# A change to a kernel

A Trainium2 kernel in raw Bass. Each change is traced through the code before it is run; then its result is given, and at the end why.

## The inputs

From the reference program:

~~~python
D_MODEL = 1024
BATCH = 1
SEQ = 512
DEPTH = 1
CHUNK = 64
N_LEFT_CHUNKS = 8
BAND = (N_LEFT_CHUNKS + 1) * CHUNK
A_HEADS = 8
A_HEAD_DIM = 64
A_WIDTH = A_HEADS * A_HEAD_DIM
REL_CLIP = 256
B_HEADS = 8
B_HEAD_DIM = 64
B_WIDTH = B_HEADS * B_HEAD_DIM
IDX_HEADS = 8
IDX_DIM = 32
TOPK_MAX = 256
Q_BLOCK = 128
ROPE_THETA = 500000.0
ROT_DIM_B = B_HEAD_DIM // 4
ROT_DIM_IDX = IDX_DIM // 4
EPS = 1e-6
NEG = -1e30
SPLIT_SIZES = (
    A_WIDTH, A_WIDTH, A_WIDTH, A_WIDTH,
    B_WIDTH, B_HEAD_DIM, B_HEAD_DIM, B_WIDTH,
    IDX_HEADS * IDX_DIM, IDX_DIM, IDX_HEADS,
    D_MODEL, D_MODEL,
)
IN_WIDTH = sum(SPLIT_SIZES)
DEPTH_2 = 2
N_MIXERS = 2
N_A_LAYERS = (DEPTH_2 + 1) // 2
N_B_LAYERS = DEPTH_2 // 2
HG_HEADS = 6
HG_KDIM = 128
HG_VDIM = 128
HG_CHUNK = 64
HG_F = HG_HEADS * HG_KDIM
HG_V = HG_HEADS * HG_VDIM
MLA_HEADS = 6
MLA_Q_LORA = 384
MLA_KV_LORA = 256
MLA_NOPE = 128
MLA_ROPE = 64
MLA_QK = MLA_NOPE + MLA_ROPE
MLA_VDIM = 128
ROPE_THETA_2 = 10000.0
MIX_W = 768
def setup_inputs(seed=0):
    out = dict(first_inputs(seed))
    for name, value in second_inputs(seed + 1).items():
        if name != "x":
            out[name + "_2"] = value
    return out
def setup_inputs(seed=0):
    import zlib
    import numpy as np
    out = dict(_drawn_inputs(seed))
    spreads = {}
    factors = {'norm_gain': 3.452,
     'b_merge': 8.0,
     'rel_bias': 5.569,
     'mix_norm_g_2': 3.402,
     'ffn_norm_g_2': 2.84,
     'mem_norm_g_2': 8.0,
     'mem_q_norm_g_2': 8.0,
     'mem_k_norm_g_2': 8.0,
     'conv_b_2': 2.913,
     'hg_lb_logits_2': 2.902,
     'hg_out_norm_g_2': 4.622,
     'mla_qa_norm_g_2': 8.0,
     'mla_kva_norm_g_2': 8.0,
     'mla_q_norm_g_2': 8.0,
     'mla_k_norm_g_2': 8.0}
    for name, (base, spread) in spreads.items():
        noise = np.random.default_rng([zlib.crc32(name.encode()), seed]).standard_normal(out[name].shape)
        drawn = base * np.exp(spread * noise) if base else spread * noise
        out[name] = __import__('jax').numpy.asarray(drawn.astype(out[name].dtype))
    for name, factor in factors.items():
        out[name] = (out[name] * factor).astype(out[name].dtype)
    return out
~~~

## The kernel

This version passes the check below. Parts that the changes do not touch are left out, as marked.

~~~python
import itertools
from contextlib import ExitStack
import numpy as np
import concourse.bass as bass
from concourse import mybir
F32 = mybir.dt.float32
F32R = mybir.dt.float32r
I32 = mybir.dt.int32
I8 = mybir.dt.int8
ALU = mybir.AluOpType
ACT = mybir.ActivationFunctionType
P = 128
TOK = 512
# ... lines 14 to 22 left out
DH = 64
NHEAD = 8
IDXH = 8
IDXD = 32
# ... lines 27 to 31 left out
RING = 4
SPLIT = 2
SLAB = 1024
# ... lines 35 to 46 left out
        self.slabs, self.banks, self.kts, self.empties = slabs, banks, kts, empties
# ... lines 48 to 50 left out
def plan_stream():
    jobs, emptied, place, before, n, u, at_ = {}, [], [], [], 0, 0, 0
    count = {"act": 0, "dve": 0}
    latest = {}
    def add(name, nslab, nbank, kts, who, among=(0, 1, 2, 3)):
# ... lines 56 to 58 left out
        for _ in range(nbank):
# ... lines 60 to 62 left out
            at_ = at_ % len(among) + 1
# ... lines 64 to 77 left out
    at_ = 0
    for k in range(KD):
        add(f"za{k}", 1, 1, KD, "act", (2, 4))
    at_ = 0
# ... lines 82 to 99 left out
    at_ = 0
# ... lines 101 to 104 left out
    at_ = 0
# ... lines 106 to 129 left out
    at_ = 0
    add("uv1", 1, NT, 2, "act", (4, 3, 0, 1))
    at_ = 0
    ffn(1)
    return jobs, emptied, place, before, n
JOBS, EMPTIED, PLACE, BEFORE, NSLAB = plan_stream()
# ... lines 136 to 156 left out
HEADS, GROUPS = plan_heads()
# ... lines 158 to 174 left out
def build(nc, stream, xt_in, memt_in, pars, convp, consts, rope_tabs, toep, masks8, resets, cz_in, pos_in, out):
    with ExitStack() as ctx:
        BASE = 16512
        KB = 1024
        def at(name, shape, kb, dt=F32):
            return nc.alloc_sbuf_tensor_at(name, shape, dt, offset=BASE + int(kb * KB))
        def bank(name):
            return ctx.enter_context(nc.psum_tensor(name, [P, TOK], F32))
        def sem(name):
            return ctx.enter_context(nc.semaphore(name))
# ... lines 185 to 187 left out
        RAW = at("RAW", [P, RING, SLAB], 48)
        WH = at("WH", [P, SPLIT, SLAB], 64, F32R)
        WL = at("WL", [P, SPLIT, SLAB], 72, F32R)
        CONST = at("CONST", [P, 7, P], 80)
        IDENT, ONES, BONES, ROTB, ROTI, ROTM, CHB = (CONST[:, i, :] for i in range(7))
# ... lines 193 to 201 left out
        TMP = at("TMP", [P, 2, TOK], 110)
        ST = at("ST", [P, 32], 114)
        NR = at("NR", [P, NT, 1], 114.25)
        HR = at("HR", [P, 2, 24, 1], 114.375)
        KS = at("KS", [P, 1, NT], 114.625)
        MX8 = at("MX8", [P, 8], 114.75)
        A0 = 115
        QA = at("QA", [P, 4, TOK], A0 + 0)
# ... lines 210 to 215 left out
        IQ = at("IQ", [P, 2, TOK], A0 + 48)
        IK = at("IK", [P, TOK], A0 + 52)
        COSI = at("COSI", [P, TOK], A0 + 54)
        SINI = at("SINI", [P, TOK], A0 + 56)
        KBT = at("KBT", [P, TOK], A0 + 58)
        COSB = at("COSB", [P, TOK], A0 + 60)
        SINB = at("SINB", [P, TOK], A0 + 62)
        VB = at("VB", [P, NT, DH], A0 + 64)
        IW = at("IW", [P, NT, IDXH], A0 + 65)
# ... lines 225 to 230 stand in the diff
        YBH = at("YBH", [P, 4, TOK], A0 + 24, F32R)
        MH = at("MH", [P, KD, TOK], A0 + 32, F32R)
        ML = at("ML", [P, KD, TOK], A0 + 48, F32R)
# ... lines 234 to 241 left out
        YH = at("YH", [P, KD, TOK], A0 + 0, F32R)
        YL = at("YL", [P, KD, TOK], A0 + 16, F32R)
        HB = at("HB", [P, HG, TOK], A0 + 0)
# ... lines 245 to 249 left out
        MSK = at("MSK", [P, 7 * DH + P], A0 + 72, I8)
        MSKI = at("MSKI", [P, 7 * DH + P], A0 + 76, I32)
# ... lines 252 to 260 left out
        QN = at("QN", [P, MLH, TOK], A0 + 0)
        KN = at("KN", [P, MLH, TOK], A0 + 16)
        QR = at("QR", [P, 3, TOK], A0 + 32)
# ... lines 264 to 268 left out
        ANG = at("ANG", [P, 3, TOK], A0 + 0)
# ... lines 270 to 275 left out
        COSM = at("COSM", [P, TOK], A0 + 80)
        SINM = at("SINM", [P, TOK], A0 + 82)
        POSI = at("POSI", [P, TOK], A0 + 84, I32)
        KPR = at("KPR", [P, TOK], A0 + 60)
        YLM = at("YLM", [P, 2, TOK], A0 + 68, F32R)
        HALF = [slice(0, DH), slice(DH, P)]
        def keys_and_queries(h, m):
            return bass.AP(tensor=HKQ[:, h, :].tensor, offset=TOK * h,
                           ap=[[2 * HG * TOK, P], [2 * m, TOK // (2 * m)], [HG * TOK + m, 2], [1, m]])
        DBS = ctx.enter_context(nc.psum_tensor("DB", [P, 4, TOK], F32))
        SC = [bank(f"SC{i}") for i in range(2)]
# ... lines 287 to 293 stand in the diff
        SUMS_AT = {"mk": (SC[0], 0), "qm0": (SC[0], 16), "hoa": (TB, 16), "hob": (TB, 32), "hoc": (TB, 40),
                   "qm1": (OB, 12), "qn": (SC[0], 28), "kn": (SC[0], 52)}
        KN0 = HEADS["kn0"][1][0]
        def square_at(idx):
# ... lines 298 to 310 left out
        raw_in = [sem(f"raw_in{i}") for i in range(RING)]
        hi_done = sem("hi_done")
        lo_done = sem("lo_done")
# ... lines 314 to 316 left out
        act_emptied = sem("act_emptied")
# ... lines 318 to 351 left out
        vb_turned = sem("vb_turned")
# ... lines 353 to 357 left out
        sum_made = sem("sum_made")
        x_back = sem("x_back")
        squared = sem("squared")
        scaled = sem("scaled")
# ... lines 362 to 367 stand in the diff
        iacc_done = sem("iacc_done")
        qk_done = sem("qk_done")
        bm_done = sem("bm_done")
        exp_done = sem("exp_done")
# ... lines 372 to 403 left out
        dve_chain = sem("dve_chain")
# ... lines 405 to 413 left out
        OUT2 = (OB, DB[3])
        EX = (DB[2], DB[3])
        HOUT = (OB[:, :], OB[:, :], DB[0], SC[0][:, :], SC[1][:, :], OB[:, :])
        MOUT = ((OB, OB), (TB, TB))
# ... lines 418 to 422 left out
        def flipped(s):
            if s["kind"] == "m0":
                return TB[:, :].rearrange("p (e w) -> p e w", e=2), PT[:, 0, :].rearrange("p (e w) -> p e w", e=2)
# ... lines 426 to 450 left out
        def steps_m(l):
            q = QM if l == 0 else QM1
            for p in range(2):
                for i in range(NT):
                    for e in range(2):
                        r = slice(DH * e, DH * e + DH)
                        h = 2 * p + e
                        c = 8 * p + 2 * i + e
                        yield dict(rq=RQM[:, c:c + 1], both=RQM[:, c - e:c - e + 2], qk=[(q[r, p, P * i:P * i + P], MKT[l][r, p, :])], w=MEM,
                                   bias=CZ[:, 0:MEM],
                                   v=[MVT[l][:, s, DH * h:DH * h + DH] for s in range(2)],
                                   bank=MOUT[l][p], o=MOUT[l][p][r, P * i:P * i + P], first=(i == 0 and e == 0), last=(i == NT - 1 and e == 1),
                                   kind=f"m{l}", grp=p)
        def steps_l():
            for j in range(0, MLH, 2):
                for i in range(NT):
                    for e in range(2):
# ... lines 468 to 470 left out
                        yield dict(rq=HR[:, GROUPS["qn"][0] % 2, c, :],
                                   both=HR[:, GROUPS["qn"][0] % 2, c - e:c - e + 2, 0], qk=[(QN[:, h, P * i:P * i + P], KN[:, h, 0:w]),
                                       (QR[r, h // 2, P * i:P * i + P], KR[r, h // 2, 0:w])], w=w,
                                   bias=CZ[:, TOK - w:TOK],
                                   v=[MV[:, s, P * h:P * h + P] for s in range(i + 1)],
                                   bank=OUT2[e], o=OUT2[e][:, P * i:P * i + P], first=(i == 0), last=(i == NT - 1),
# ... lines 477 to 486 left out
        for name, it in (("ab", list(steps_a()) + list(steps_b())), ("m0", list(steps_m(0))),
                         ("lm", list(steps_lm()))):
# ... lines 489 to 506 left out
        def _(sp):
            sp.dma_start(RAW[:, 0, :], stream[0]).then_inc(raw_in[0], 16)
            for k in range(0, KD, 2):
                sp.dma_start(X[:, k, :], xt_in[k]).then_inc(x_in[k], 16)
                if k == 4:
                    sp.dma_start(RAW[:, 1, :], stream[1]).then_inc(raw_in[1], 16)
            sp.dma_start(CONST[:, :, :], consts).then_inc(consts_in, 16)
            for j in range(2, RING):
                sp.dma_start(RAW[:, j, :], stream[j]).then_inc(raw_in[j], 16)
            for i, t in enumerate((COSI, SINI, COSB, SINB)):
# ... lines 517 to 523 stand in the diff
                                 ).then_inc(raw_in[j], 16)
            for n in range(NSLAB // RING * RING, NSLAB):
                sp.wait_ge(lo_done, n - RING + 1)
                sp.dma_start(RAW[:, n % RING, :], stream[n]).then_inc(raw_in[n % RING], 16)
            for m in range(KD):
                sp.wait_ge(dve_emptied, EMPTIED[JOBS[f"dn1{m}"].banks[0]][1])
                sp.dma_start(out[m], X[:, m, :]).then_inc(out_done, 16)
            sp.wait_ge(out_done, 16 * KD)
        @block.gpsimd
        def _(pool):
            def low(j, n):
                s = j % SPLIT
                pool.wait_ge(hi_done, n + 1)
                nc.gpsimd.tensor_tensor(WL[:, s, :], RAW[:, j, :], WH[:, s, :].bitcast(F32),
                                        ALU.subtract).then_inc(lo_done, 1)
            def lows(first, end):
                a, b = -(-first // RING), end // RING
                for n in range(first, a * RING):
                    low(n % RING, n)
                with pool.Fori(a, b) as it:
                    for j in range(RING):
                        low(j, it * RING + j)
                for n in range(b * RING, end):
                    low(n % RING, n)
            def low_in_halves(n):
                a, b = slice(0, SLAB // 2), slice(SLAB // 2, SLAB)
                pool.wait_ge(hi_half, HALVED.index(n) + 1)
                nc.gpsimd.tensor_tensor(WL[:, n % SPLIT, a], RAW[:, n % RING, a], WH[:, n % SPLIT, a].bitcast(F32),
                                        ALU.subtract).then_inc(lo_half, 1)
                pool.wait_ge(hi_done, n + 1)
                nc.gpsimd.tensor_tensor(WL[:, n % SPLIT, b], RAW[:, n % RING, b], WH[:, n % SPLIT, b].bitcast(F32),
                                        ALU.subtract).then_inc(lo_done, 1)
            s0 = JOBS["hg0"].slabs[0]
            nc.gpsimd.memset(QBT[:, :, :], 0.0).then_inc(turn_clear, 1)
# ... lines 558 to 596 left out
        def _(pe):
            mm = nc.tensor.matmul
            def wait_empty(u):
                if BEFORE[u] is not None:
                    who, c = EMPTIED[BEFORE[u]]
                    pe.wait_ge(act_emptied if who == "act" else dve_emptied, c)
# ... lines 603 to 605 left out
            def feature_tiles(name, hi, lo, n=TOK, xready=None, inputs=None):
# ... lines 607 to 610 left out
                for k in range(job.kts):
# ... lines 612 to 615 left out
                    elif k % 8 == 0 or sl in HALVED and k % 8 == 4:
                        pe.wait_ge(lo_done, sl + 1)
# ... lines 618 to 630 left out
            def packed_tiles(name, operands):
# ... lines 632 to 634 left out
                pe.wait_ge(lo_done, sl + 1)
                for a, (hi, lo) in enumerate(operands):
                    wait_empty(job.banks[a])
# ... lines 638 to 650 left out
            def token_tiles(name, hi, lo, n, tiles=NT, xready=None):
                job = JOBS[name]
                per = job.kts // len(job.slabs)
                for j, sl in enumerate(job.slabs):
                    s = sl % SPLIT
                    for kk in range(per):
# ... lines 657 to 659 left out
                        elif kk == (per // 2 if sl in HALVED else 0):
                            pe.wait_ge(lo_done, sl + 1)
                        if xready is not None:
                            pe.wait_ge(xl_done, xready + k + 1)
                        for t in range(tiles):
                            if k == 0:
                                wait_empty(job.banks[t])
# ... lines 667 to 685 left out
            def spread(o, src):
                for t in range(src.shape[-1] // P):
                    last = nc.tensor.transpose(o[:, P * t:P * t + P], src[:, P * t:P * t + P], IDENT)
# ... lines 689 to 695 left out
            def norm_spread(q, n=TOK):
                pe.wait_ge(rs_ready, rooted(q) + 1)
                if q == 3:
                    spread(OB, TMP[:, 0, 0:n]).then_inc(rs_spread, 1)
                else:
                    spread(SC[1], RS[:, 0:n]).then_inc(rs_spread, 1)
            def attention(seg, banks_read, beside=None, pieces=lambda k: 2 * (k >= 2), third=(), turned=()):
# ... lines 703 to 705 left out
                for k in range(n + 3):
                    if k < n:
# ... lines 708 to 714 left out
                        for a in range(len(pair[0]["qk"])):
                            for s in pair:
                                if s["kind"] == "m1" and s is pair[1]:
                                    pe.wait_ge(qk_done, s["g"])
                                last = mm(s["score"][:, 0:s["w"]], *s["qk"][a], start=(a == 0), stop=(a == len(s["qk"]) - 1))
# ... lines 720 to 723 left out
                    if k >= 3:
                        pair = seg[k - 3]
                        pe.wait_ge(pt_done, pair[0]["g"] // 2 + 1)
                        if pair[0]["first"] and pair[1]["left"]:
# ... lines 728 to 730 left out
                        for t in range(nv):
                            for e, s in enumerate(pair):
                                last = mm(s["o"], s["v"][t], pt[:, e, P * t:P * t + P], start=(t == 0), stop=(t == nv - 1))
                        last.then_inc(pv_done, 1)
                    if 2 <= k < n + 2:
# ... lines 736 to 742 left out
                            pe.wait_ge(nrm_done, s["g"] + 1)
                            for t in range(s["w"] // P):
                                last = nc.tensor.transpose(tb[:, e, P * t:P * t + P], PROB[s["g"] % 4][:, P * t:P * t + P], IDENT)
# ... lines 746 to 754 stand in the diff
                q0, names, m, nt = GROUPS[group]
                bank_, c0 = SUMS_AT[group]
                idxs = HEADS[names[a]][1]
                c = c0 + m * nt * a
                o, idx = bank_[:, c:c + m * nt], idxs[part]
                mat = BONES[:, 0:P:DH] if m == 2 else ONES[:, 0:1]
                sq = (TMP[:, int(names[a][2]) % 2, :] if group[:2] == "ho" else square_at(idx))[:, 0:P * nt]
                pe.wait_ge(hs_sq, idx + 1)
                if group == "qn":
                    o = bank_[:, c0 + 8 * (a // 2) + (a % 2) * (part == 0):c0 + 8 * (a // 2) + 8]
                    mat = BONES[:, 0:P:DH] if part else mat
                    sum_cols(o, sq, mat, part == 1 and a == 0, part == 0 and a == MLH - 1, 2).then_inc(hs_ss, 1)
                else:
                    sum_cols(o, sq, mat, part == 0, part == len(idxs) - 1).then_inc(hs_ss, 1)
            def head_spread(name, bank_=None):
# ... lines 770 to 775 left out
                src = HB[:, int(name[2]), :] if group[:2] == "ho" else RH[q % 2]
                if group == "mk":
                    c = slice(MEM * (q % 2), MEM * (q % 2) + MEM)
                    bank_, src = (SC[1], OB)[q // 2][:, c], RH[q // 2][:, c]
                spread(bank_ if bank_ is not None else (SC[1], OB)[q % 2], src[:, 0:n]).then_inc(hs_rb, 1)
            pe.wait_ge(zeros_set, 1)
            for _ in range(5):
                mm(OB[:, :], PT[:, 0, 0:P], PT[:, 0, :], start=True, stop=True)
            feature_job("vbiw", xh, xl, xready=0)
            feature_job("iq0", xh, xl)
            pe.wait_ge(consts_in, 16)
            for k, _ in enumerate(feature_tiles("iq1", xh, xl)):
                if k == 4:
                    norm_sum(0)
                    pe.wait_ge(*emptied("vbiw"))
                    for t in range(NT):
                        last = nc.tensor.transpose(TB[:, 128 * t:128 * t + 72], SQ[0:72, 1, P * t:P * t + P],
                                                   IDENT[0:72, 0:72])
# ... lines 794 to 809 stand in the diff
                        pe.wait_ge(irelu_done, n)
                    for h in range(4):
                        r = slice(IDXD * h, IDXD * h + IDXD)
                        mm(LOGIT[h][:, 0:P * (i + 1)], IQ[r, four, P * i:P * i + P], IK[r, 0:P * (i + 1)],
# ... lines 814 to 821 left out
            pe.wait_ge(*emptied("ka3", dve_emptied))
            pe.wait_ge(*emptied("va"))
            gates = itertools.chain(*(feature_tiles(k, xh, xl) for k in [f"za{k}" for k in range(KD)] + ["zb0"]))
            attention(segments["ab"], [], gates, lambda k: 2 if k < 32 else 1, turned=[emptied("gb3"), (roped, 8)])
# ... lines 826 to 859 left out
            feature_job("qm00", xh, xl, inputs=lambda j: emptied(f"o1_{j}", dve_emptied))
# ... lines 861 to 916 left out
            first, second = (feature_tiles(f"wo0{k}", lambda j: YH[:, WO0[j], :],
                                           lambda j: YL[:, YLSLOT[WO0[j]], :] if WO0[j] < HG else YLM[:, WO0[j] - HG, :],
                                           inputs=output_ready) for k in range(2))
            def output_spread(a):
                pe.wait_ge(*((ho_out, 4), (ho_out, 5), emptied("hg4", dve_emptied), (lv_cp, 59), (lv_cp, 60), (ho_out, 6))[a])
# ... lines 922 to 927 left out
            for h in range(HG):
                tiles = GATE_AT.get(h, [1, 2, 3, 4, 5, 7, 7, 8])
                for l in range(10):
                    if l:
                        level(h, l)
                    if h and l == 6:
                        if h == 1:
                            pe.wait_ge(*emptied("hg0", dve_emptied))
# ... lines 936 to 969 left out
            def tail(l, hi, lo, ni, inputs, jobs=range(KD)):
# ... lines 971 to 982 left out
                with pe.Fori(1, FF // 2) as it:
                    for j in range(4):
                        pe.wait_ge(dve_emptied, it * 4 + (d0 + j))
                        pe.wait_ge(lo_done, it * 4 + (s0 + j + 1))
# ... lines 987 to 997 left out
                with pe.Fori(0, KD // 4) as it:
                    for j in range(4):
                        pe.wait_ge(dve_emptied, it * 4 + (d0 + j))
                        o = DB[j][:, :]
                        for k in range(FF):
                            sl = s0 + 3 * j + k // 8
                            s, c = sl % SPLIT, slice(P * (k % 8), P * (k % 8) + P)
                            if k % 8 == 0:
                                pe.wait_ge(lo_done, it * 12 + (sl + 1))
# ... lines 1007 to 1021 left out
            sum_cols(OB[:, 4:8], SQ[:, 0, :], ONES[:, 0:1]).then_inc(lat_ss, 1)
# ... lines 1023 to 1035 left out
            pe.wait_ge(*emptied("ckv1", dve_emptied))
            packed_job("ukn0", [ckv] * 4)
            pe.wait_ge(lat_acc, 2)
            sum_cols(OB[:, 8:12], PB[:, 0, :], ONES[:, 0:1]).then_inc(lat_ss, 1)
# ... lines 1040 to 1045 left out
            pe.wait_ge(*emptied("cq2", dve_emptied))
# ... lines 1047 to 1077 left out
            pe.wait_ge(roped, 12)
# ... lines 1079 to 1091 left out
        def _(act):
            A = nc.scalar.activation
            split_next = [0]
            def high(n, turn=0, turns=0):
                if n >= SPLIT:
                    act.wait_ge(slab_used, turn * turns + (n - SPLIT + 1))
                act.wait_ge(raw_in[n % RING], turn * (16 * turns // RING) + 16 * (n // RING + 1))
                if n in HALVED:
                    A(WH[:, n % SPLIT, 0:SLAB // 2], RAW[:, n % RING, 0:SLAB // 2], ACT.Copy).then_inc(hi_half, 1)
                    A(WH[:, n % SPLIT, SLAB // 2:], RAW[:, n % RING, SLAB // 2:], ACT.Copy).then_inc(hi_done, 1)
                else:
                    A(WH[:, n % SPLIT, :], RAW[:, n % RING, :], ACT.Copy).then_inc(hi_done, 1)
# ... lines 1104 to 1114 left out
            def evac(name, dst, func=ACT.Copy, t=0, width=TOK, **kw):
                job_ready(name)
                A(dst, DB[JOBS[name].bank(t)][:, 0:width], func, **kw).then_inc(act_emptied, 1)
            def norm_squares(ni, src, ready, n=TOK, tiles=range(KD)):
                for k in tiles:
# ... lines 1120 to 1122 left out
                    A(SQ[:, k % 2, 0:n] if k else PB[:, 0, 0:n], src(k), ACT.Square).then_inc(sq_done, 1)
# ... lines 1124 to 1132 left out
            def late_tile(k, dk, b, gain, final=None):
# ... lines 1134 to 1140 left out
                A(flat(X[:, dk, :]), DB[b][:, :], ACT.Copy).then_inc(x_back, 1)
            def head_square(idx, src, n=TOK):
# ... lines 1143 to 1148 left out
                A(square_at(idx)[:, 0:n], src, ACT.Square).then_inc(hs_sq, 1)
# ... lines 1150 to 1158 left out
            def attention(seg, after=None, ending=None, outputs=False):
                n = len(seg)
                def high_out(pair):
                    for s in pair:
                        if s["last"]:
                            act.wait_ge(pv_done, s["g"] // 2 + 1)
                            A(YH1[:, s["grp"] + 6 * (s["kind"] == "m1"), :], s["bank"][:, :], ACT.Copy).then_inc(o_high, 1)
                for k in range(n + 1):
# ... lines 1167 to 1178 left out
                    if k >= 1:
# ... lines 1180 to 1184 left out
                        A(pt, tb, ACT.Copy).then_inc(pt_done, 1)
# ... lines 1186 to 1206 left out
            A(SQ[0:72, 1, :], DB[JOBS["vbiw"].bank()][0:72, :], ACT.Copy).then_inc(act_emptied, 1)
            norm_std(0)
            evac("iq0", IQ[:, 0, :])
            act.wait_ge(lb_e, 1)
            A(LBC[:, 0:18], LBC[:, 0:18], ACT.Exp).then_inc(lb_e, 1)
            act.wait_ge(vb_turned, 1)
            turned = TB[:, :].rearrange("p (t n) -> p t n", n=P)
            act.wait_ge(col_ready, 1)
            for t in range(NT):
                A(IW[:, t, :], turned[:, t, DH:DH + IDXH], ACT.Identity, scale=ST[:, 20 + t:21 + t])
                last = A(VB[:, t, :], turned[:, t, 0:DH], ACT.Identity, scale=NR[:, t, :])
            last.then_inc(vb_turned, 1)
            evac("iq1", IQ[:, 1, :])
# ... lines 1220 to 1226 stand in the diff
            split_past("qa0")
            split_past("qa1")
            n = 0
# ... lines 1230 to 1241 left out
            act.wait_ge(roped, 4)
# ... lines 1243 to 1248 left out
            for t in range(NT):
                A(VA[:, t, :], DB[JOBS["va"].bank(t)][:, :], ACT.Identity, scale=NR[:, t, :]).then_inc(act_emptied, 1)
                if t == 0:
                    split_past("va")
            for k in range(4):
                evac(f"qb{k}", QB[:, k, :], scale=DH ** -0.5)
            act.wait_ge(turn_clear, 1)
            act.wait_ge(act_emptied, EMPTIED[JOBS["qb3"].banks[0]][1])
            for h in range(P // DH):
                for to, at_ in ((DH * h, DH * h + 8), (DH * h + 8, DH * h)):
                    act.dma_start(QBT[to:to + 8, :, :], QB[at_:at_ + 8, :, :]).then_inc(qb_turned, 16)
# ... lines 1260 to 1267 left out
            def next_bias(s):
                done, at_ = divmod(s["g"] // 2 - 5, 4)
                if s is segments["ab"][s["g"] // 2][0] and at_ == 0 and done >= 0:
# ... lines 1271 to 1275 left out
            act.wait_ge(act_emptied, EMPTIED[JOBS["za7"].banks[0]][1])
# ... lines 1277 to 1303 left out
            def memory_values(l):
                job_ready(f"mv{l}")
                for t in range(2):
                    A(MVT[l][:, t, :], DB[JOBS[f"mv{l}"].bank(t)][:, 0:MEM], ACT.Identity, scale=ST[:, 28 + t:29 + t]
                      ).then_inc(act_emptied, 1)
            def memory_squares(l):
                for k in range(2):
                    act.wait_ge(dve_emptied, EMPTIED[JOBS[f"mk{l}{k}"].banks[0]][1])
# ... lines 1312 to 1326 left out
            act.wait_ge(act_emptied, EMPTIED[JOBS["qm01"].banks[0]][1])
            for k in range(2):
                head_square(HEADS[f"qm0{k}"][1][0], QM[:, k, :])
            for k in range(HG):
# ... lines 1331 to 1337 left out
                A(HK[:, k, :], b[:, :], ACT.Sigmoid, scale=-1.0).then_inc(act_emptied, 1)
            for k in range(HG):
                act.wait_ge(act_emptied, EMPTIED[JOBS[f"hf{k}"].banks[0]][1])
                A(HB[:, k, :], HB[:, k, :], ACT.Ln, scale=LBC[:, 30 + k:31 + k], bias=LBC[:, 24 + k:25 + k]).then_inc(hf_ln, 1)
            for k in range(HG):
                split_past(f"hq{k}")
                act.wait_ge(rscaled, HG + k + 1)
                A(HQ[:, k, :], DB[JOBS[f"hq{k}"].bank()], ACT.Silu).then_inc(act_emptied, 1)
            def values(k, tiles=range(NT)):
                for t in tiles:
                    A(HV[:, t, 384 * k:384 * k + 384], DB[JOBS[f"hv{k}"].bank(t)][:, 0:384], ACT.Identity,
                      scale=ST[:, 24 + t:25 + t]).then_inc(act_emptied, 1)
# ... lines 1350 to 1368 left out
            act.wait_ge(act_emptied, EMPTIED[JOBS["hv1"].banks[1]][1])
# ... lines 1370 to 1372 left out
            def head_out(h):
                act.wait_ge(ho_mm, h + 1)
                A(HQ[:, h, :], OB[:, :], ACT.Copy).then_inc(ho_out, 1)
# ... lines 1376 to 1378 left out
            def square(use, src):
                if use >= 2:
                    act.wait_ge(hs_ss, HEADS[f"ho{use - 2}"][1][0] + 1)
                A(TMP[:, use % 2, :], src, ACT.Square).then_inc(hs_sq, 1)
            def output_high(h, bank_):
                act.wait_ge(out_made, h + 1)
                A(YH[:, h, :], bank_, ACT.Copy).then_inc(yh_made, 1)
# ... lines 1386 to 1423 left out
            def tail(l, ni):
# ... lines 1425 to 1430 left out
                with act.Fori(0, FF // 2) as it:
                    for jj in range(2):
# ... lines 1433 to 1441 left out
                        act.wait_ge(dve_emptied, it * 4 + (EMPTIED[u0 + 2 * jj][1]))
# ... lines 1443 to 1458 left out
            def evacuated(name, t=0):
                act.wait_ge(act_emptied, EMPTIED[JOBS[name].banks[t]][1])
# ... lines 1461 to 1491 left out
            def key_factors(*heads):
                for h in heads:
                    q = spread_of(f"kn{h}")
                    act.wait_ge(hs_rb, q - 1)
                    A(RH[q % 2].rearrange("p (t n) -> p t n", n=P) if q % 2 else RS[:, :].rearrange("p (t n) -> p t n", n=P),
                      HR[:, GROUPS["kn"][0] % 2, NT * h:NT * h + NT, :].broadcast_to([P, NT, P]), ACT.Copy).then_inc(hs_bc, 1)
            for k in range(3):
# ... lines 1499 to 1501 left out
                A(QR[:, k, :], b[:, :], ACT.Identity, scale=col("qn", 1)).then_inc(act_emptied, 1)
# ... lines 1503 to 1519 left out
            def head_values(k):
                act.wait_ge(slab_used, JOBS[f"uv{k}"].done)
                for t in range(NT):
                    A(MV[:, t, 384 * k:384 * k + 384], DB[JOBS[f"uv{k}"].bank(t)][:, 0:384], ACT.Identity,
                      scale=VSCALE[:, t:t + 1]).then_inc(act_emptied, 1)
# ... lines 1525 to 1537 left out
        def _(dve):
# ... lines 1539 to 1560 left out
            def first_out(name, dst, scale=1.0):
                dve.wait_ge(slab_used, JOBS[name].done)
                V.scalar_tensor_tensor(dst, DB[JOBS[name].bank()], scale, ROOT0[:, :], ALU.mult, ALU.mult).then_inc(dve_emptied, 1)
            def split_out(hi, lo, src, signal=None):
# ... lines 1565 to 1568 left out
                else:
                    last.then_inc(signal, 1)
            def rope(r, x, cos, sin, turned, ready):
                dve.wait_ge(*ready)
                if r:
                    dve.wait_ge(roped, r)
                link(V.tensor_tensor(TMP[:, 0, :], turned, sin, ALU.mult))
                link(V.tensor_tensor(x, x, cos, ALU.mult))
                V.tensor_tensor(x, x, TMP[:, 0, :], ALU.add).then_inc(roped, 1)
# ... lines 1578 to 1603 left out
            def group_out(s):
                dve.wait_ge(pv_done, s["g"] // 2 + 1)
                p, src = s["grp"], s["bank"][:, :]
                if s["kind"] in "ab":
# ... lines 1608 to 1610 left out
                    src = TMP[:, 0, :]
# ... lines 1612 to 1614 left out
                else:
                    t = p + 6 * (s["kind"] == "m1")
                    dve.wait_ge(o_high, LATENT_OUT[t] - 10)
                    V.tensor_tensor(YL1[:, t, :], src, YH1[:, t, :].bitcast(F32), ALU.subtract).then_inc(o_out, 1)
                    return
                link(V.tensor_copy(hi[:, t, :], src))
                yield
                low = YLM[:, p, :] if s["kind"] == "m0" else lo[:, t, :]
                V.tensor_tensor(low, src, hi[:, t, :].bitcast(F32), ALU.subtract).then_inc(o_out, 1)
                if src is not s["bank"]:
                    dve.wait_ge(o_out, s["group"] + 1)
            def attention(seg, beside=None, keep=False, between=None):
# ... lines 1627 to 1636 left out
                for k in range(n + 4):
# ... lines 1638 to 1641 left out
                    if k < n:
                        for s in seg[k]:
                            g = s["g"]
                            if s["kind"] == "a" and s["first"]:
# ... lines 1646 to 1653 left out
                        if "rq" in s:
                            dve.wait_ge(score_read, s["g"] + 1 - SCALED0)
                            least = ST[:, s["g"] % 4 - 1:s["g"] % 4 + 1]
                            V.scalar_tensor_tensor(least, least, -1.0, s["both"], ALU.mult, ALU.mult).then_inc(bm_done, 2)
# ... lines 1658 to 1668 left out
                for group in () if keep else leaving:
                    for _ in group:
                        pass
                dve.wait_ge(tr_done, seg[-1][0]["g"] // 2 + 1)
# ... lines 1673 to 1678 stand in the diff
                dve.wait_ge(xh_done, k + 1)
                V.scalar_tensor_tensor(XL[:, k, :], X[:, k, :], col("norm_gain", k), XH[:, k, :].bitcast(F32), ALU.mult,
                                       ALU.subtract).then_inc(xl_done, 1)
            for k in range(1, KD):
# ... lines 1683 to 1694 left out
            V.tensor_scalar(ST[:, 20:24], NR[:, :, 0], float(IDXH ** -0.5 * IDXD ** -0.5), None, ALU.mult).then_inc(col_ready, 1)
# ... lines 1696 to 1703 left out
            for l in range(2):
                link(V.tensor_tensor(GAINM[l], col(f"mq{l}"), col(f"mk{l}"), ALU.mult))
            link(V.tensor_tensor(GAIN2, PAR[:, c1:c1 + KD], PAR[:, c2:c2 + KD], ALU.mult))
            V.tensor_scalar(mx, om, float(P ** -0.5), None, ALU.mult).then_inc(lb_done, 1)
# ... lines 1708 to 1720 stand in the diff
                w = P * (i + 1)
                sc = MB[:, off:off + w]
                for h in range(IDXH):
                    dve.wait_ge(irelu_done, n + 1)
# ... lines 1725 to 1731 left out
                    if n in (4, 8):
                        first_out(f"qa{n // 4 + 1}", QA[:, n // 4 + 1, :], DH ** -0.5)
                    elif n % 4 == 0:
                        first_out(f"ka{n // 4 - 3}", KA[:, n // 4 - 3, :])
# ... lines 1736 to 1752 left out
            for k in range(8):
                first_scaled(SCALED[k])
                if 2 <= k < 6:
                    rope(2 + k, QB[:, k - 2, :], COSB[:, :], SINB[:, :], QBT[:, k - 2, :], (qb_turned, 16 * 4))
# ... lines 1757 to 1763 left out
            for k in range(KD):
# ... lines 1765 to 1769 left out
                dve.wait_ge(act_emptied, EMPTIED[JOBS[f"zb{k}"].banks[0]][1])
                V.tensor_tensor(TMP[:, 1, :], DB[j.bank(1)][:, :], SQ[:, k % 2, :], ALU.mult).then_inc(dve_emptied, 1)
                dve.wait_ge(dve_emptied, EMPTIED[j.banks[1]][1])
# ... lines 1773 to 1777 left out
            link(V.memset(TB[:, :], 0.0))
            link(V.memset(OB[:, :], 0.0))
# ... lines 1780 to 1800 left out
            V.tensor_copy(PB[:, 2, :], TB[:, :]).then_inc(acc_done, 1)
            V.tensor_copy(TMP[:, 1, :], OB[:, :]).then_inc(acc_done, 1)
# ... lines 1803 to 1816 left out
            for src, dst in ((24, RS), (20, TMP[:, 0, :])):
                V.tensor_copy(dst[:, 0:TOK].rearrange("p (t n) -> p t n", n=P),
                              ST[:, src:src + 4].rearrange("p (t o) -> p t o", o=1).broadcast_to([P, NT, P])).then_inc(rs_ready, 1)
# ... lines 1820 to 1878 left out
            def output_made(h, bank_):
                dve.wait_ge(hs_rb, spread_of(f"ho{h}") + 1)
                link(V.scalar_tensor_tensor(bank_, HQ[:, h, :], LBC[:, 0:1], bank_, ALU.mult, ALU.mult))
                dve.wait_ge(dve_emptied, EMPTIED[JOBS[f"hg{h}"].banks[0]][1])
                V.tensor_tensor(bank_, bank_, HGT[:, h, :], ALU.mult).then_inc(out_made, 1)
            def output_gated(h):
                dve.wait_ge(hs_sq, HEADS[f"ho{h}"][1][0] + 1)
                dve.wait_ge(dve_emptied, EMPTIED[JOBS[f"hg{h}"].banks[0]][1])
# ... lines 1887 to 1912 left out
            def place(h, l):
# ... lines 1914 to 1922 left out
                if l < 7:
                    m = LEVELS[l]
                    V.copy_predicated(PT[:, h % 2, :].rearrange("p (t n s m) -> p t n s m", t=NT, s=2, m=m)[:, :, :, 1, :],
                                      MSK[:, DH * l:DH * l + DH].rearrange("p (t n m) -> p t n m", t=1, m=m
                                                                           ).broadcast_to([P, NT, DH // m, m]),
                                      s[:, 0:DH * NT].rearrange("p (t n m) -> p t n m", t=NT, m=m)).then_inc(lv_cp, 1)
# ... lines 1929 to 1985 left out
            def tail(l, ni, gain):
# ... lines 1987 to 2030 left out
                with dve.Fori(0, KD // 4) as it:
# ... lines 2032 to 2046 left out
            def angle(i):
                dst, quarter = ANG[:, 2 * i, :], 0.25 * i
                link(V.tensor_scalar(turns, ang, float(1 / (2 * np.pi)), quarter, ALU.mult, ALU.add))
                link(V.tensor_scalar(turns, turns, ROUND, ROUND, ALU.add, ALU.subtract))
                link(V.scalar_tensor_tensor(dst, turns, -TURN[0], ang, ALU.mult, ALU.add))
                link(V.scalar_tensor_tensor(dst, turns, -TURN[1], dst, ALU.mult, ALU.add))
                link(V.scalar_tensor_tensor(dst, turns, -TURN[2], dst, ALU.mult, ALU.add))
                link(V.tensor_scalar(dst, dst, float(2 * np.pi * quarter), HALFTURN, ALU.add, ALU.min))
                V.tensor_scalar(dst, dst, -HALFTURN, None, ALU.max).then_inc(ang_done, 1)
# ... lines 2056 to 2058 left out
            link(V.tensor_scalar(EPSM, VAR, DH * EPS, None, ALU.mult))
# ... lines 2060 to 2070 left out
            V.tensor_scalar(KPR[:, :], DB[JOBS["kpe"].bank()], col("kn", 1), None, ALU.mult).then_inc(dve_emptied, 1)
            dve.wait_ge(lat_ss, 1)
            link(V.scalar_tensor_tensor(VKV2[:, 0:4], OB[:, 4:8], 1.0 / 256, EPSV, ALU.mult, ALU.add))
# ... lines 2074 to 2088 left out
            link(V.scalar_tensor_tensor(EPSQ, OB[:, 8:12], 1.0 / 384, EPSV, ALU.mult, ALU.add))
            link(V.tensor_scalar(EPSQ, EPSQ, 192 * EPS, None, ALU.mult))
            dve.wait_ge(kv_spread, 1)
            dve.wait_ge(dve_emptied, EMPTIED[JOBS["kpe"].banks[0]][1])
# ... lines 2093 to 2099 stand in the diff
            V.tensor_tensor(kn.rearrange("p (h t) -> p h t", t=NT), SC[0][:, c:c + 24].rearrange("p (h t) -> p h t", t=NT),
                            KS[:, :, :].broadcast_to([P, MLH, NT]), ALU.add).then_inc(kn_sum, 1)
# ... lines 2102 to 2116 stand in the diff
            qn, c = HR[:, GROUPS["qn"][0] % 2, 0:24, 0], SUMS_AT["qn"][1]
            V.tensor_tensor(qn.rearrange("p (k t e) -> p k t e", k=3, e=2),
                            SC[0][:, c:c + 24].rearrange("p (k t e) -> p k t e", k=3, e=2),
                            EPSQ.rearrange("p (k t e) -> p k t e", k=1, e=1).broadcast_to([P, 3, NT, 2]), ALU.add
# ... lines 2121 to 2126 left out
def host_layout(inputs):
# ... lines 2128 to 2132 left out
    stream = np.zeros((NSLAB, P, SLAB), np.float32)
    def tiles(w):
        return w.reshape(-1, P, w.shape[1]).transpose(1, 0, 2)
    def feature(name, w):
        t = tiles(w)
        for a, n in enumerate(JOBS[name].slabs):
            part = t[:, 8 * a:8 * a + 8, :]
            stream[n, :, :part.shape[1] * P] = part.reshape(P, -1)
    def packed(name, ws):
        stream[JOBS[name].slabs[0], :, :P * JOBS[name].kts * len(ws)] = np.concatenate(
            [tiles(w) for w in ws], 1).reshape(P, -1)
    def token(name, w):
        t, slabs = tiles(w), JOBS[name].slabs
        per = t.shape[1] // len(slabs)
        for a, n in enumerate(slabs):
            part = t[:, per * a:per * a + per, :]
            stream[n, :, :per * w.shape[1]] = part.reshape(P, -1)
    def c(w, k):
        return w[:, P * k:P * k + P]
    feature("vbiw", np.concatenate([vb, iw, np.zeros((D, P - DH - IDXH), np.float32)], 1))
    feature("iq0", c(iq, 0))
    feature("iq1", c(iq, 1))
    feature("ikb", np.concatenate([kb, ik, np.zeros((D, P - DH - IDXD), np.float32)], 1))
# ... lines 2156 to 2220 left out
        for half in range(2):
# ... lines 2222 to 2224 left out
    def rotation(head, rot, sign):
        m, half = np.zeros((P, P), np.float32), rot // 2
# ... lines 2227 to 2236 left out
    def rope_table(head, rot):
        half = rot // 2
# ... lines 2239 to 2248 left out
    at_ = 256 + np.minimum(part - c_ + TOK - P, 256)
# ... lines 2250 to 2258 left out
    return dict(stream=stream, xt=xt, memt=memt, pars=pars, convp=convp, consts=consts, rope=rope_tabs,
                toep=toep, masks8=masks8, resets=resets, cz=cz, pos=f["positions_2"][0].astype(np.int32))
# ... lines 2261 to 2274 left out
~~~

## The check

Each version is built for the chip and then run in the instruction-level simulator with its race detector on. The run must end, and the outputs must be finite and agree with the reference within bounds. A version can fail by a data race, a semaphore race, a deadlock, NaN or inf, wrong values, a read of memory that it has not written, or a refusal by the build. The simulator fills memory that was never written with NaN and refuses most reads of bytes that still belong to an earlier tile.

## Change 1, to the kernel above

~~~diff
--- before.py
+++ after.py
@@ -225,6 +225,9 @@
         MB = at("MB", [P, 1152], A0 + 66)
         ZA = at("ZA", [P, KD, TOK], A0 + 71)
         QBT = at("QBT", [P, 4, TOK], A0 + 71)
+        IQT = at("IQT", [P, 2, TOK], A0 + 79)
+        IKT = at("IKT", [P, TOK], A0 + 83)
+        KBTT = at("KBTT", [P, TOK], A0 + 85)
         YAH = at("YAH", [P, 4, TOK], A0 + 0, F32R)
         YAL = at("YAL", [P, 4, TOK], A0 + 8, F32R)
         YBL = at("YBL", [P, 4, TOK], A0 + 16, F32R)
@@ -287,7 +290,6 @@
         TB = bank("TB")
         OB = bank("OB")
         DB = [DBS[:, i, :] for i in range(4)] + [TB[:, :]]
-        RB = [TB, OB]
         RH = [RS, SB[:, 1, :]]
         LOGIT = (SC[0], SC[1], TB, OB)
         RELU = (SB[:, 0, :], SB[:, 1, :], PB[:, 0, :], PB[:, 1, :])
@@ -362,6 +364,10 @@
         rot_done = sem("rot_done")
         turn_clear = sem("turn_clear")
         qb_turned = sem("qb_turned")
+        iq_turned = sem("iq_turned")
+        ik_turned = sem("ik_turned")
+        kb_turned = sem("kb_turned")
+        ik_copied = sem("ik_copied")
         roped = sem("roped")
         ilog_done = sem("ilog_done")
         irelu_done = sem("irelu_done")
@@ -517,7 +523,23 @@
                 sp.dma_start(t[:, :], rope_tabs[i]).then_inc(tabs_in, 16)
             sp.dma_start(CZ[:, :], cz_in).then_inc(tabs_in, 16)
             sp.dma_start(CW[:, :, :, :], convp).then_inc(tabs_in, 16)
-            with sp.Fori(1, NSLAB // RING) as it:
+            def turn_halves(dst, src, at_, head, half, signal):
+                for h in range(P // head):
+                    a = at_(h)
+                    sp.dma_start(dst[head * h:head * h + half], src[a + half:a + 2 * half]).then_inc(signal, 16)
+                    sp.dma_start(dst[head * h + half:head * h + 2 * half], src[a:a + half]).then_inc(signal, 16)
+            for n in range(RING, 4 * RING):
+                if n == 7:
+                    sp.wait_ge(turn_clear, 2)
+                    sp.wait_ge(act_emptied, EMPTIED[JOBS["iq1"].banks[0]][1])
+                    turn_halves(IQT, IQ, lambda h: IDXD * h, IDXD, 4, iq_turned)
+                    sp.wait_ge(ik_copied, 1)
+                    turn_halves(IKT, IK, lambda h: 0, IDXD, 4, ik_turned)
+                    sp.wait_ge(act_emptied, EMPTIED[JOBS["ikb"].banks[0]][1])
+                    turn_halves(KBTT, KBT, lambda h: 0, DH, 8, kb_turned)
+                sp.wait_ge(lo_done, n - RING + 1)
+                sp.dma_start(RAW[:, n % RING, :], stream[n]).then_inc(raw_in[n % RING], 16)
+            with sp.Fori(4, NSLAB // RING) as it:
                 for j in range(RING):
                     sp.wait_ge(lo_done, it * RING + (j - RING + 1))
                     sp.dma_start(RAW[:, j, :], stream[bass.ds(it * RING + j, 1)].rearrange("o p n -> (o p) n")
@@ -746,9 +768,8 @@
                         last.then_inc(tr_done, 1)
             def rotate(r, mat, src, ready):
                 pe.wait_ge(*ready)
-                if r >= 2:
-                    pe.wait_ge(roped, r - 1 if r < 8 else r)
-                mm(RB[r % 2 if r < 8 else 0][:, :], mat, src, start=True, stop=True).then_inc(rot_done, 1)
+                pe.wait_ge(roped, r)
+                mm(TB[:, :], mat, src, start=True, stop=True).then_inc(rot_done, 1)
             def emptied(name, by=act_emptied):
                 return by, EMPTIED[JOBS[name].banks[-1]][1]
             def head_sum(group, a, part=0):
@@ -794,16 +815,12 @@
                     last.then_inc(vb_turned, 1)
             norm_spread(0)
             feature_job("ikb", xh, xl)
-            pe.wait_ge(vb_turned, 2)
-            rotate(0, ROTI, IQ[:, 0, :], emptied("iq0"))
-            rotate(1, ROTI, IQ[:, 1, :], emptied("iq1"))
             feature_job("qa0", xh, xl)
-            rotate(2, ROTI, IK[:, :], emptied("ikb"))
-            rotate(3, ROTB, KBT[:, :], emptied("ikb"))
             feature_job("qa1", xh, xl)
             n = 0
             fill = ["qa2", "qa3", "ka0", "ka1", "ka2", "ka3"]
-            pe.wait_ge(roped, 4)
+            pe.wait_ge(vb_turned, 2)
+            pe.wait_ge(roped, 3)
             for i in range(1, NT):
                 for four in range(IDXH // 4):
                     if n:
@@ -1220,7 +1237,7 @@
             job_ready("ikb")
             both = DB[JOBS["ikb"].bank()]
             for a in range(P // IDXD):
-                A(IK[IDXD * a:IDXD * a + IDXD, :], both[DH:DH + IDXD, :], ACT.Copy)
+                A(IK[IDXD * a:IDXD * a + IDXD, :], both[DH:DH + IDXD, :], ACT.Copy).then_inc(ik_copied, 1)
             for half in HALF:
                 last = A(KBT[half, :], both[0:DH, :], ACT.Copy)
             last.then_inc(act_emptied, 1)
@@ -1673,6 +1690,9 @@
                 return itertools.chain(*leaving)
             V.memset(ST[:, 31:32], 1.0).then_inc(one_set, 1)
             V.memset(PT[:, 0, :], 0.0).then_inc(zeros_set, 1)
+            V.memset(IQT[:, :, :], 0.0)
+            V.memset(IKT[:, :], 0.0)
+            V.memset(KBTT[:, :], 0.0).then_inc(turn_clear, 1)
             dve.wait_ge(pars_in, 16)
             for k in range(KD):
                 dve.wait_ge(x_in[k], 16)
@@ -1708,13 +1728,14 @@
             dve.wait_ge(tabs_in, 16 * 6)
             for table in (COSI, SINI):
                 link(V.tensor_tensor(table[:, :], table[:, :], ROOT0[:, :], ALU.mult))
-            rope(0, IQ[:, 0, :], COSI[:, :], SINI[:, :], TB[:, :], (rot_done, 1))
-            rope(1, IQ[:, 1, :], COSI[:, :], SINI[:, :], OB[:, :], (rot_done, 2))
+            rope(0, IQ[:, 0, :], COSI[:, :], SINI[:, :], IQT[:, 0, :], (iq_turned, 16 * 8))
+            rope(1, IQ[:, 1, :], COSI[:, :], SINI[:, :], IQT[:, 1, :], (iq_turned, 16 * 8))
+            first_out("qa0", QA[:, 0, :], DH ** -0.5)
+            dve.wait_ge(ik_copied, P // IDXD)
+            rope(2, IK[:, :], COSI[:, :], SINI[:, :], IKT[:, :], (ik_turned, 16 * 8))
             for table in (COSB, SINB):
                 link(V.tensor_tensor(table[:, :], table[:, :], ROOT0[:, :], ALU.mult))
-            first_out("qa0", QA[:, 0, :], DH ** -0.5)
-            rope(2, IK[:, :], COSI[:, :], SINI[:, :], TB[:, :], (rot_done, 3))
-            rope(3, KBT[:, :], COSB[:, :], SINB[:, :], OB[:, :], (rot_done, 4))
+            rope(3, KBT[:, :], COSB[:, :], SINB[:, :], KBTT[:, :], (kb_turned, 16 * 4))
             first_out("qa1", QA[:, 1, :], DH ** -0.5)
             n, off = 0, 0
             for i in range(1, NT):
@@ -2093,7 +2114,7 @@
             V.tensor_tensor(KPR[:, :], KPR[:, :], SC[1][:, :], ALU.mult).then_inc(gain_done, 1)
             dve.wait_ge(sin_done, 2)
             dve.wait_ge(gain_done, 1)
-            rope(8, KPR[:, :], COSM[:, :], SINM[:, :], TB[:, :], (rot_done, 5))
+            rope(8, KPR[:, :], COSM[:, :], SINM[:, :], TB[:, :], (rot_done, 1))
             dve.wait_ge(roped, 9)
             dve.wait_ge(hs_ss, HEADS["kn5"][1][0] + 1)
             kn, c = HR[:, GROUPS["kn"][0] % 2, 0:24, 0], SUMS_AT["kn"][1]
@@ -2102,15 +2123,15 @@
             query_sums("qm1")
             dve.wait_ge(kn_std, 1)
             V.reciprocal(kn, kn).then_inc(kn_root, 1)
-            rope(9, QR[:, 0, :], COSM[:, :], SINM[:, :], TB[:, :], (rot_done, 6))
+            rope(9, QR[:, 0, :], COSM[:, :], SINM[:, :], TB[:, :], (rot_done, 2))
             def keys(*heads):
                 for h in heads:
                     r, half = head_root(f"kn{h}"), HALF[h % 2]
                     link(V.scalar_tensor_tensor(KN[:, h, :], KN[:, h, :], GAINQK, r, ALU.mult, ALU.mult))
                     V.tensor_tensor(KR[half, h // 2, :], KPR[half, :], r[half], ALU.mult).then_inc(hs_done, 1)
-            rope(10, QR[:, 1, :], COSM[:, :], SINM[:, :], TB[:, :], (rot_done, 7))
+            rope(10, QR[:, 1, :], COSM[:, :], SINM[:, :], TB[:, :], (rot_done, 3))
             keys(0, 1)
-            rope(11, QR[:, 2, :], COSM[:, :], SINM[:, :], TB[:, :], (rot_done, 8))
+            rope(11, QR[:, 2, :], COSM[:, :], SINM[:, :], TB[:, :], (rot_done, 4))
             keys(2, 3, 4, 5)
             query_roots("qm1")
             dve.wait_ge(hs_ss, max(HEADS[f"qn{h}"][1][0] for h in range(MLH)) + 1)
~~~

### Trace

1. Hunks in order.
 - IQT (A0+79..83), IKT (83..85), KBTT (85..87) are added inside ZA's range.
 - RB is removed.
 - Semaphores iq_turned, ik_turned, kb_turned and ik_copied are added.
 - SP gets `turn_halves`, an unrolled slab loop for n=4..15 with the half swaps at n=7, and a Fori starting at 4.
 - `rotate` always writes TB and waits `roped` r.
 - PE loses four rotations; `vb_turned` 2 moves after qa1; the wait on `roped` drops from 4 to 3.
 - ACT adds `ik_copied` on each IK copy.
 - DVE adds three memsets with one increment of `turn_clear`.
 - DVE ropes 0..3 read the swapped buffers; first_out("qa0") and the COSB/SINB scaling move.
 - rot_done targets 5..8 become 1..4.

2. Placement. QBT is 4·512·4 = 8 KiB, 71..79, so IQT starts where it ends. IQT is 4 KiB, IKT and KBTT 2 KiB each, ending at A0+87. ZA is 16 KiB at 71, also ending at 87. The top does not grow. MB is 1152·4 = 4.5 KiB, ending at 70.5. COSM (80..84) and POSI (84..86) also lie in ZA's range and serve the later MLA part. Owners named on lines 252 to 260 are left out.

3. Does ZA overwrite the swapped buffers while DVE still reads them? ZA is filled in the za jobs. ACT has `act.wait_ge(roped, 4)` ahead of va, qb and za in its program. `roped` reaches 4 after rope(3), the last reader of KBTT, and each rope links its reads before its final add. IQT and IKT were read in ropes 0..2. All reads are over by then.

4. Are the new buffers fully written before they are read? rope multiplies all 128 partitions of `turned` by `sin`. IQT, IKT and KBTT are memset whole on DVE, and the third memset increments `turn_clear`. The Trainium skill describes VectorE's queue as strict FIFO, so the last completion stands for the earlier two. SP waits `turn_clear` 2 before any swap, so zeros precede DMA bytes.

5. `turn_clear` now has two incrementers, Pool's memset of QBT and DVE. SP's target 2 needs both. ACT keeps `act.wait_ge(turn_clear, 1)`, meant for QBT. Could DVE's increment alone let ACT through? On ACT that line comes after `act.wait_ge(roped, 4)`. `roped` 1 already requires `iq_turned` 128, whose DMAs were issued after SP saw `turn_clear` 2. So both increments are ordered before ACT's wait by SP, the DMAs, DVE and `roped`. The value is 2 by then and QBT is clear.

6. Swap counts.
 - IQ: head 32, half 4, h=0..3, two DMAs each: 8·16 = 128 = `16 * 8`. For h=3, IQT[96:100] takes IQ[100:104] and IQT[100:104] takes IQ[96:100].
 - IK: the source is always partitions 0..7; eight DMAs, 128.
 - KBT: head 64, half 8, two heads: four DMAs, 64 = `16 * 4`.
 Each wait asks for the full total, so partial completions cannot satisfy it. That is the Trainium skill's condition for DMA semaphores (DMA: Bandwidth & Descriptors).

7. Sources. IQ: SP waits act_emptied of iq1; iq0 is evacuated earlier on the same ACT queue. IK: `ik_copied` 1 is the first copy, a=0, which writes IK[0:32]; the DMAs read only 0..7. The copies a=1..3 touch partitions 32..127, hence no overlap. KBT: the wait on ikb's act_emptied follows both halves. DVE then overwrites IQ, IK and KBT only after the corresponding full swap count, and for IK also after `ik_copied` 4. The in-place writes therefore follow the DMA reads.

8. Sign. Did the matrices carry a minus that a plain swap loses? The existing q path swaps halves into QBT with no sign and uses SINB, while k used ROTB with the same SINB. For these to agree the sign must lie in SINB. `rope_table(head, rot)` takes no sign and builds both tables, so SINI has the same convention; `rotation(head, rot, sign)` leaves the third matrix free to differ. The bodies are left out, but the printed signatures support the plain swap for IQ and IK.

9. Scaling. ROOT0 multiplies COSI and SINI before rope(0), and COSB and SINB before rope(3), with `link` each time. first_out("qa0") still precedes qa1, so the order of dve_emptied holds. rope(2) waits `roped` 2, which protects TMP.

10. Deadlock at n=7. By then SP has issued slabs 0..6. vbiw, iq0, iq1 and ikb take slabs 0..3; qa0 and qa1 take 4 and 5. Evacuating iq1 and ikb needs only 0..3, plus ACT splitting two slabs ahead, through 5. The tables were issued earlier on SP. Pool's QBT memset and DVE's memsets come before their main work. DVE's first_out("qa0") needs slab 4, already issued; PE then waits `roped` 3, whose DMAs need nothing of slab 7. Nothing waits in a circle on the printed lines.

11. Slab loop. n=4 waits lo_done 1; n=7 waits 4; n=15 waits 12. Fori then begins at it=4: j=0 waits 16+0-3 = 13 and loads slab 16. No slab is skipped or doubled, and the tail is unchanged.

12. PE's `roped` 3. The logits read IQ and IK only; ropes 0, 1, 2 cover those. KBT serves the later b attention, which is given `(roped, 8)`. LOGIT uses SC[0], SC[1], TB and OB. TB's last reader is ACT, covered by the moved `vb_turned` 2. SC[1] held ROOT0's spread, read on DVE before the tables are scaled, hence before `roped` 3. OB held only warm-up products. The removed rotation waits on `roped` guarded banks that those rotations no longer write.

13. Late rotations. Before, r>=8 waited `roped` r and used RB[0], which is TB; the new lines state the same. With four early rotations gone, rot_done 1..4 are the four late ones.

14. Legality. The memsets are fp32 in SBUF on DVE; the swaps are plain same-dtype SBUF DMAs on SP, with partitions in dim 0. Partial indexing such as `src[a:a + half]` resembles `r[half]` and `stream[n]`.

15. Forecast: a pass. The riskiest new access is ACT's wait on the shared `turn_clear`, closed by `act.wait_ge(roped, 4)`, with SP's `turn_clear` 2 behind it. Residual risk lies in the left-out owners of A0+79..87 and the bodies of the rotation tables.

Verdict before the run: it passes the check (chance of passing: 80 in 100).

### Result

The version passed the check.

## Why change 1 passed

A near version failed with a data race:

~~~text
RaceCondition: Single-core race (core 0)
READ(IK_79) without proper synchronization with prior op WRITE(IK_79) which is Activation instruction #44, but this READ is only synchronized with Activation instructions through #43.
Prior Instruction I-7160 : ACT Activation out=[dt.float32@IK_79_set+16384:[[512, 32], [1, 512]]] in=[dt.float32@DB_set+132608:[[2048, 32], [1, 512]], 0, 1, 0] func=ActivationFunctionType.Copy 
Current Instruction I-9464 : DVE TensorTensor wait:S[dve_chain]>=22 out=[dt.float32@IK_79_set:[[512, 128], [1, 512]]] in=[dt.float32@IK_79_set:[[512, 128], [1, 512]], dt.float32@COSI_80_set:[[512, 128], [1, 512]]] op=AluOpType.mult  update:S[dve_chain]++1
~~~

From that version to this one:

~~~diff
--- before.py
+++ after.py
@@ -368,5 +368,5 @@
         ik_turned = sem("ik_turned")
         kb_turned = sem("kb_turned")
-        ik_first = sem("ik_first")
+        ik_copied = sem("ik_copied")
         roped = sem("roped")
         ilog_done = sem("ilog_done")
@@ -534,5 +534,5 @@
                     sp.wait_ge(act_emptied, EMPTIED[JOBS["iq1"].banks[0]][1])
                     turn_halves(IQT, IQ, lambda h: IDXD * h, IDXD, 4, iq_turned)
-                    sp.wait_ge(ik_first, 1)
+                    sp.wait_ge(ik_copied, 1)
                     turn_halves(IKT, IK, lambda h: 0, IDXD, 4, ik_turned)
                     sp.wait_ge(act_emptied, EMPTIED[JOBS["ikb"].banks[0]][1])
@@ -1238,7 +1238,5 @@
             both = DB[JOBS["ikb"].bank()]
             for a in range(P // IDXD):
-                first = A(IK[IDXD * a:IDXD * a + IDXD, :], both[DH:DH + IDXD, :], ACT.Copy)
-                if a == 0:
-                    first.then_inc(ik_first, 1)
+                A(IK[IDXD * a:IDXD * a + IDXD, :], both[DH:DH + IDXD, :], ACT.Copy).then_inc(ik_copied, 1)
             for half in HALF:
                 last = A(KBT[half, :], both[0:DH, :], ACT.Copy)
@@ -1734,4 +1732,5 @@
             rope(1, IQ[:, 1, :], COSI[:, :], SINI[:, :], IQT[:, 1, :], (iq_turned, 16 * 8))
             first_out("qa0", QA[:, 0, :], DH ** -0.5)
+            dve.wait_ge(ik_copied, P // IDXD)
             rope(2, IK[:, :], COSI[:, :], SINI[:, :], IKT[:, :], (ik_turned, 16 * 8))
             for table in (COSB, SINB):
~~~

The weakest place is `rope(2, IK[:, :], ...)`. Its `x` operand is all 128 partitions of IK, which ACT writes in four copies of 32. In the earlier passing kernel `rotate(2, ROTI, IK[:, :], emptied("ikb"))` waited for ACT's last evacuation, and DVE waited on `rot_done`. The swap needs only the first copy, since it reads partitions 0..7, so `ik_turned` 128 orders DVE behind copy a=0 alone.

The near version shows this. Its message has DVE I-9464 reading IK against ACT I-7160 writing from +16384 elements, which at 512 per partition is partition 32, copy a=1. It calls that write instruction #44, with DVE synchronized only through #43, so #43 is likely copy a=0. There only `if a == 0` incremented.

Here every copy carries `.then_inc(ik_copied, 1)`, and `dve.wait_ge(ik_copied, P // IDXD)` asks for 128 // 32 = 4, which needs all four. The message shows one case of the rule that a read needs synchronization with each prior write it overlaps. The two versions show that a DMA that read one part does not supply it for the rest. No chip run is shown.

The trace in hindsight. The forecast was right. Step 7 decided it: copies a=1..3 lie outside the swapped rows, and DVE overwrites IK "also after `ik_copied` 4".

Step 2 is false in "COSM (80..84)": COSM is 2 KiB, A0+80 to A0+82, and SINM fills 82 to 84. The conclusion stands.

Step 4's "the last completion stands for the earlier two" goes past the skill page, which gives VectorE's queue as strict FIFO; the checker accepted it. Step 8's signs, step 10's slab numbers and step 12's banks SC[1] and OB rest partly on left-out lines. The pass settles, for the simulator, the sign, the owners of A0+79 to A0+87 and the absence of deadlock.

To carry over. When a matrix product that waited for a whole tile gives way to a DMA that reads only part of it, check that the engine reading the whole tile still waits for every partial write, not just the one the DMA needed.
